# A change to a kernel

A Trainium2 kernel in raw Bass. Each change is traced through the code before it is run; then its result is given, and at the end why.

## The inputs

From the reference program:

~~~python
D_MODEL = 1024
BATCH = 1
SEQ = 128
DEPTH = 1
DEC_BATCH = 1
DEC_SEQ = 512
PAST_LEN = 128
GRID_W = 64
POS_BASE = 10000.0
N_DIR = 2
CONV_W = 4
LN_EPS = 1e-5
RMS_EPS = 1e-6
H_A = 4
DK_A = 128
DV_A = 128
QK_A = H_A * DK_A
W_A = H_A * DV_A
QKV_A = 2 * QK_A + W_A
CHUNK_A = 64
W_B = 512
NB_B = 4
BW_B = W_B // NB_B
LRU_C = 8.0
H_C = 4
DK_C = 128
DV_C = 128
QK_C = H_C * DK_C
W_C = H_C * DV_C
CHUNK_C = 64
N_GROUPS = 4
E_PER_GROUP = 8
N_EXPERTS = N_GROUPS * E_PER_GROUP
TOP_K = 2
D_EXPERT = 256
DN_ALPHA = (2 * DEPTH) ** 0.25
DN_BETA = (8 * DEPTH) ** -0.25
IN_SIZES = (QKV_A, W_B, W_A, N_DIR * H_A, N_DIR * H_A, W_B, QK_C, QK_C, W_C, W_C, N_DIR * H_C, N_DIR * H_C, 3 * D_MODEL)
N_IN = sum(IN_SIZES)
kernel_name = 'hybrid_bidir_deltanet_rglru_mlstm_hmoe_step'
~~~

The reference program's inputs, by name, type and shape:

~~~text
x_prompt: float32 [1, 128, 1024]
x_sample: float32 [1, 512, 1024]
state_delta: float32 [1, 1, 2, 4, 128, 128]
state_lru: float32 [1, 1, 2, 512]
state_mlstm_C: float32 [1, 1, 2, 4, 128, 128]
state_mlstm_n: float32 [1, 1, 2, 4, 128]
state_mlstm_m: float32 [1, 1, 2, 4]
c: float32 [1, 1024]
c_ctx: float32 [1024]
w_mod: float32 [1, 1024, 6144]
b_mod: float32 [1, 6144]
w_in: float32 [1, 1024, 8224]
conv_a: float32 [1, 4, 1536]
delta_a_log: float32 [1, 2, 4]
delta_dt_bias: float32 [1, 2, 4]
delta_norm: float32 [1, 128]
conv_b_w: float32 [1, 4, 512]
conv_b_b: float32 [1, 512]
lru_wa: float32 [1, 2, 4, 128, 128]
lru_ba: float32 [1, 2, 512]
lru_wx: float32 [1, 2, 4, 128, 128]
lru_bx: float32 [1, 2, 512]
lru_lambda: float32 [1, 2, 512]
mlstm_bi: float32 [1, 2, 4]
mlstm_bf: float32 [1, 2, 4]
mlstm_norm: float32 [1, 512]
w_pa: float32 [1, 512, 1024]
w_pb: float32 [1, 512, 1024]
w_pc: float32 [1, 512, 1024]
w_out: float32 [1, 1024, 1024]
ln1_g: float32 [1, 1024]
ln1_b: float32 [1, 1024]
ln2_g: float32 [1, 1024]
ln2_b: float32 [1, 1024]
w_rg: float32 [1, 1024, 4]
b_rg: float32 [1, 4]
w_re: float32 [1, 1024, 32]
b_re: float32 [1, 32]
w_e1: float32 [1, 32, 1024, 256]
w_e3: float32 [1, 32, 1024, 256]
w_e2: float32 [1, 32, 256, 1024]
~~~

## The kernel

This version passes the check below. Parts that the changes do not touch are left out, as marked.

~~~python
import math
import concourse.bass as bass
from concourse import mybir
F32 = mybir.dt.float32
I32 = mybir.dt.int32
ALU = mybir.AluOpType
ACT = mybir.ActivationFunctionType
AX = mybir.AxisListType.X
P = 128
D = 1024
KD = D // P
T_CTX, T_LAT = 128, 512
T = T_CTX + T_LAT
NT = T // P
H = 4
HD = 128
LN_EPS, RMS_EPS = 1e-5, 1e-6
ALPHA = 2.0 ** 0.25
NG, EPG = 4, 8
# ... lines 20 to 25 left out
C_ID, C_TRI, C_ONE, C_NEG, C_SU, C_IOTA, C_COL = 0, 128, 384, 512, 768, 896, 1536
# ... lines 27 to 31 left out
V_BMOD, V_CONVA, V_CONVB, V_CONVBB, V_BA, V_BX, V_LAM, V_DN, V_MN, V_SLRU, V_SN = 0, 48, 96, 112, 116, 124, 132, 140, 141, 145, 153
N_VEC = 161
R_ALOG, R_DT, R_BI, R_BF, R_M, R_BRG, R_BRE = 0, 8, 16, 24, 32, 40, 44
N_ROW = 76
RING = 2
# ... lines 37 to 43 left out
class Steps:
    def __init__(self, nc, name, labels):
        self.sem = nc.alloc_semaphore(name)
        self.at = {x: n + 1 for n, x in enumerate(labels)}
        self.n, self.count = 0, len(labels)
        assert len(self.at) == len(labels), name
    def step(self, *label):
        self.n += 1
        assert self.at[label] == self.n, (label, self.at[label], self.n)
        return self.sem
    def after(self, *label):
        return self.at[label]
# ... lines 56 to 60 left out
    def after(self, *label, turn):
        return (turn + 1) * self.count + self.at[label]
def program(nc, A, O, stop=99):
    cursor = [0]
    def sb(name, shape, dt=F32):
        n = 4
        for s in shape[1:]:
            n *= s
        off = cursor[0]
        cursor[0] = off + (n + 31) // 32 * 32
        assert cursor[0] <= 229344, (name, cursor[0])
        return nc.alloc_sbuf_tensor_at(name, list(shape), dt, offset=off)
    cursor[0] = (nc.sbuf_base + 63) // 64 * 64
    bank = [nc.alloc_psum_tensor(f"bank{i}", [P, 512], F32) for i in range(8)]
    def bc(ap, *shape):
        return ap.to_broadcast(list(shape))
    def heads(ap, n=HD):
        return ap.rearrange("p (h i) -> p h i", h=H)
    cst = sb("cst", [P, N_CONST])
    lev_off = cursor[0]
    cursor[0] += 7168
    cond = nc.alloc_sbuf_tensor_at("cond", [P, KD, 32], F32, offset=lev_off)
    vec = sb("vec", [P, N_VEC])
# ... lines 84 to 94 left out
    ones = cst[:, C_ONE:C_ONE + P]
# ... lines 96 to 106 left out
    def store(sp, out, in_):
        stores[0] += 16
        sp.dma_start(out, in_).then_inc(stored, 16)
# ... lines 110 to 119 left out
    base0 = cursor[0]
# ... lines 121 to 131 left out
    cursor[0] = w_small_off + KD * 32 * 4
# ... lines 133 to 259 left out
    cursor[0] = base0
# ... lines 261 to 339 left out
    with nc.Block("proj1", no_gpsimd_drain=True) as block:
# ... lines 341 to 370 left out
        def _(pe):
# ... lines 372 to 405 left out
            for m in range(5):
                block_ready(pe, m)
                for j in range(4):
# ... lines 409 to 412 left out
                    lat, ctx = bank[2 * (c % 2)], bank[2 * (c % 2) + 1]
# ... lines 414 to 432 left out
                            pe.wait_ge(v1.sem, v1.after("sm", 0))
# ... lines 434 to 442 left out
        def _(act):
# ... lines 444 to 447 left out
            act.wait_ge(v1.sem, v1.after("sm", 5))
            act.activation(spn[:], spn[:], ACT.Exp).then_inc(a1.step("sm", 0), 1)
            act.activation(smg[:, :, 0:8], smg[:, :, 0:8], ACT.Tanh, scale=0.5).then_inc(a1.step("sm", 1), 1)
            act.wait_ge(a1.sem, a1.after("sm", 0))
            act.activation(spn[:], spn[:], ACT.Ln, bias=col(E_ONE)).then_inc(a1.step("sm", 2), 1)
            for c in range(C1):
# ... lines 454 to 465 left out
                        act.wait_ge(v1.sem, v1.after("sm", 11))
# ... lines 467 to 475 left out
                lat = bank[2 * (c % 2)]
# ... lines 477 to 505 left out
        def _(dve):
# ... lines 507 to 513 left out
            dve.tensor_copy(smg[:], bank[6][:, 0:160].rearrange("p (t s) -> p t s", s=32)).then_inc(v1.step("sm", 0), 1)
            dve.wait_ge(v1.sem, v1.after("sm", 0))
# ... lines 516 to 521 left out
            dve.wait_ge(v1.sem, v1.after("sm", 2))
            dve.tensor_scalar(spx[:, 40:80], spx[:, 40:80], -1.0, None, ALU.mult).then_inc(v1.step("sm", 4), 1)
            dve.wait_ge(v1.sem, v1.after("sm", 4))
            dve.scalar_tensor_tensor(spn[:], spx[:], -1.0, spx[:], ALU.mult, ALU.min).then_inc(v1.step("sm", 5), 1)
            dve.wait_ge(a1.sem, a1.after("sm", 2))
            dve.scalar_tensor_tensor(spx[:], spx[:], 0.0, spn[:], ALU.max, ALU.add).then_inc(v1.step("sm", 6), 1)
            dve.wait_ge(v1.sem, v1.after("sm", 6))
# ... lines 529 to 532 left out
            dve.tensor_scalar(hn[:, 0, :], spx[:, 80:88], 2.0, None, ALU.mult).then_inc(v1.step("sm", 9), 1)
            dve.tensor_scalar(hn[:, 1, :], spx[:, 80:88], -4.0, None, ALU.mult).then_inc(v1.step("sm", 10), 1)
            dve.tensor_scalar(smg[:, :, 0:8], smg[:, :, 0:8], 0.5, 0.5, ALU.mult, ALU.add).then_inc(v1.step("sm", 11), 1)
# ... lines 536 to 621 left out
    cursor[0] = stage1_keep
    k_tm = sb("k_tm", [P, NT, H * HD])
    v_tm = sb("v_tm", [P, NT, H * HD])
    stage2_keep = cursor[0]
    gl = nc.alloc_sbuf_tensor_at("dl_gelu", [P, H, T], F32, offset=stage1_keep + NT * H * HD * 4)
# ... lines 627 to 633 stand in the diff
    w_, qk_, qd_, kd_ = (two(x) for x in ("dl_w", "dl_qk", "dl_qd", "dl_kd"))
    tmp = sb("dl_tmp", [P, 2, 240])
    cursor[0] = stage2_keep + 18432
    xb = nc.alloc_sbuf_tensor_at("dl_x", [P, 2, BS, BS], F32, offset=stage2_keep)
    xt = nc.alloc_sbuf_tensor_at("dl_xt", [P, 2, BS, BS], F32, offset=stage2_keep + 8192)
    dt_ = [two(f"dl_dt{b}") for b in range(2)]
    n_off = cursor[0]
    n_all = sb("dl_n", [P, NT, 2, H, P])
# ... lines 642 to 647 stand in the diff
    orms = nc.alloc_sbuf_tensor_at("dl_orms", [P, NT, H * P], F32, offset=n_off + NT * H * P * 4)
    qc_off = stage2_keep + 51584
    assert cursor[0] <= qc_off
# ... lines 651 to 662 stand in the diff
    x_dram = nc.dram_tensor("delta_x_blocks", (2, NT, H, 4, BS, BS), F32, kind="Internal").ap()
    xt_dram = nc.dram_tensor("delta_xt_blocks", (2, NT, H, 4, BS, BS), F32, kind="Internal").ap()
    got_s = nc.alloc_semaphore("got_delta_state")
    got_n = nc.alloc_semaphore("got_n_blocks")
# ... lines 667 to 677 left out
    DENSE = [("q", j) for j in range(4)] + [("k", j) for j in range(4)] + [("v", t) for t in range(NT)] + [("z", j) for j in range(4)]
    pd = Steps(nc, "qkvz_tensor", DENSE)
    ad = Steps(nc, "qkvz_scalar", DENSE)
# ... lines 681 to 702 left out
    lv += [("gl", 0), ("gl", 1), ("gl", 2), ("turn",)] + [(x, i) for i in range(1, BS - 1) for x in ("m", "c")] + [("one",), ("xt",)]
# ... lines 704 to 709 left out
        la += pair("egb", g) + pair("qdec", g) + pair("u", g) + ([("f5", g + 1)] + pair("vb", g + 1) + pair("kd", g + 1)
                                                                 + pair("dT", g + 1) + [("f6", g + 1)] if more else [])
        lv += pair("B", g) + pair("qd", g) + pair("qkm", g) + sil("a", g) + pair("s", g) + ([("x5", g + 1)] if more else []) + sil("b", g) + pair("o", g)
        lv += (pair("w", g + 1) + [("x6", g + 1)] if more else []) + sil("c", g)
# ... lines 714 to 720 stand in the diff
    p3, g3 = Steps(nc, "delta_tensor", lp), Steps(nc, "delta_gpsimd", lg)
    def dense_banks(n):
        if DENSE[n][0] == "z":
            return bank[0], bank[1]
# ... lines 725 to 730 left out
    with nc.Block("delta", no_gpsimd_drain=True) as block:
        @block.sync
        def _(sp):
# ... lines 734 to 751 left out
            def load_inverse(g):
                if g:
                    sp.wait_ge(g3.sem, g3.after("d", g, 1))
                else:
                    sp.wait_ge(g3.sem, g3.after("dt", 1, 1))
                for d in range(2):
                    t = tile_of(g, d)
                    for r in range(4):
                        b = slice(BS * r, BS * r + BS)
                        src = (x_dram if d else xt_dram)[d, t].rearrange("h r i j -> r i h j")[r]
                        sp.dma_start(heads(dt_[g % 2][d][:])[b, :, b], src).then_inc(got_d[g % 2], 16)
                    for r in ((1, 3) if d else (0, 2)):
                        b = slice(BS * r, BS * r + BS)
                        src = (xt_dram if d else x_dram)[d, t].rearrange("h r i j -> r i h j")[r]
                        sp.dma_start(heads(dd_[d][:])[b, :, b], src).then_inc(got_d[g % 2], 16)
# ... lines 767 to 783 left out
        def _(pe):
            def dense_units():
                for n, (kind, j) in enumerate(DENSE):
                    if kind == "z":
                        if j:
                            pe.wait_ge(v3.sem, v3.after("sil", j - 1))
                        else:
                            pe.wait_ge(got_z, 16)
                            pe.wait_ge(ad.sem, ad.after("v", NT - 1))
                        slot = 0
                    else:
# ... lines 795 to 798 left out
                        if n >= 2:
                            pe.wait_ge(ad.sem, ad.after(*DENSE[n - 2]))
                    lat, ctx = dense_banks(n)
                    for k in range(KD):
# ... lines 803 to 809 left out
                        if k == KD - 1:
                            mm.then_inc(pd.step(kind, j), 1)
# ... lines 812 to 818 left out
            def hd(t, h):
                return t[:, P * h:P * h + P]
# ... lines 821 to 840 left out
                        pe.wait_ge(v3.sem, v3.after("A", t - 1, d))
# ... lines 842 to 990 left out
            def gate_unit(j):
# ... lines 992 to 998 left out
                lat, ctx = bank[2 * (j % 2)], bank[2 * (j % 2) + 1]
# ... lines 1000 to 1004 left out
            def square_sum(t):
# ... lines 1006 to 1011 left out
                pe.matmul(r_bank(n % 2)[:, :], ones, osq[:, t, :], start=True, stop=True).then_inc(p3.step("rms", t), 1)
# ... lines 1013 to 1017 left out
            for t in range(NT):
                if t >= 2:
                    pe.wait_ge(v3.sem, v3.after("kt", t - 2))
                else:
                    pe.wait_ge(v3.sem, v3.after("o", NT - 1, 1))
                    pe.wait_ge(ad.sem, ad.after("k", 3))
                for h in range(H):
                    mm = pe.transpose(hd(o_bank(t % 2), h), kc[:, h, tok(t)], ident)
# ... lines 1026 to 1028 left out
        def _(act):
            def evac(*slot):
                for n in finished[slot]:
                    kind, j = DENSE[n]
                    lat, ctx = dense_banks(n)
                    act.wait_ge(pd.sem, pd.after(kind, j))
                    if kind == "z":
# ... lines 1036 to 1042 stand in the diff
                        act.activation(to[:, j, 0:P], ctx[:, 0:P], ACT.Copy, scale=scale).then_inc(ad.step(kind, j), 1)
            def hs(t, h):
                return t[:, P * h:P * h + P]
            def weigh(g):
                for d in range(2):
# ... lines 1048 to 1053 left out
                    for h in range(H):
                        ins = act.activation(hs(w_[d], h), hs(v_tm[:, t, :], h), ACT.Copy, scale=smg[:, t, 4 * d + h:4 * d + h + 1])
                    ins.then_inc(a3.step("vb", g, d), 1)
                for d in range(2):
# ... lines 1058 to 1060 left out
                    for h in range(H):
                        at = 80 + 20 * d + 4 * t + h
# ... lines 1063 to 1082 left out
                    act.wait_ge(v3.sem, v3.after("A", t, d))
# ... lines 1084 to 1096 left out
            for t in range(NT):
                act.wait_ge(p3.sem, p3.after("v", t))
                act.activation(v_tm[:, t, :], bank[4 + t % 4][:, :], ACT.Copy).then_inc(a3.step("v", t), 1)
            evac("sub")
            act.wait_ge(v3.sem, v3.after("norm", QUERIES[-1]))
            for t in range(NT):
                act.wait_ge(p3.sem, p3.after("k", t))
                act.activation(k_tm[:, t, :], bank[4 + t % 4][:, :], ACT.Copy).then_inc(a3.step("k", t), 1)
            weigh(0)
            def fold(x, g):
                act.wait_ge(p3.sem, p3.after(x, g))
                act.activation(f_[:].rearrange("p d h c -> p (d h c)"), bx[:, :], ACT.Copy).then_inc(a3.step(x, g), 1)
            def turned(g):
                for d in range(2):
                    act.wait_ge(p3.sem, p3.after("dT", g, d))
                    act.activation(dd_[d][:], (bx, by)[d][:, :], ACT.Copy).then_inc(a3.step("dT", g, d), 1)
# ... lines 1113 to 1119 left out
            for g in range(NT):
# ... lines 1121 to 1130 left out
                for d in range(2):
# ... lines 1132 to 1134 left out
                    act.activation(u_[d][:], r_bank(d)[:, :], ACT.Copy).then_inc(a3.step("u", g, d), 1)
# ... lines 1136 to 1148 left out
            for n, t in enumerate(DONE):
                act.wait_ge(p3.sem, p3.after("rms", t))
                act.activation(orms[:, t, :], r_bank(n % 2)[:, :], ACT.Ln, scale=1.0 / HD, bias=col(E_RMS)).then_inc(a3.step("oln", t), 1)
# ... lines 1152 to 1154 left out
            for j in range(4):
                act.wait_ge(p3.sem, p3.after("og", j))
                lat, ctx = bank[2 * (j % 2)], bank[2 * (j % 2) + 1]
                act.activation(og[:, j, P:T], lat[:, :], ACT.Tanh, scale=0.5)
                act.activation(og[:, j, 0:P], ctx[:, 0:P], ACT.Tanh, scale=0.5).then_inc(a3.step("og", j), 1)
        @block.gpsimd
        def _(pool):
            pool.memset(dd_[0][:], 0.0).then_inc(g3.step("d", 0, 0), 1)
            for d in range(2):
# ... lines 1164 to 1169 stand in the diff
                if g > 1:
                    for d in range(2):
                        pool.wait_ge(p3.sem, p3.after("u", g - 2, d))
                        pool.memset(dt_[g % 2][d][:], 0.0).then_inc(g3.step("dt", g, d), 1)
                pool.wait_ge(p3.sem, p3.after("x6", g - 1))
                for d in range(2):
                    pool.memset(dd_[d][:], 0.0).then_inc(g3.step("d", g, d), 1)
        @block.vector
        def _(dve):
# ... lines 1179 to 1194 left out
            def gcol(t, d, h):
                at = 20 * d + 4 * t + h
# ... lines 1197 to 1210 left out
            for t in range(NT):
                if t + 1 < NT:
                    arg(t + 1)
                for d in range(2):
                    dve.wait_ge(p3.sem, p3.after("kk", t))
                    dve.wait_ge(a3.sem, a3.after("dec", t, d))
                    for h in range(H):
                        at = 20 * d + 4 * t + h
# ... lines 1219 to 1240 left out
            dve.memset(xb[0:NB, :, :, :].rearrange("p d i j -> p d (i j)")[:, :, 0:BS * BS:BS + 1], 1.0).then_inc(v3.step("one"), 1)
            dve.wait_ge(v3.sem, v3.after("one"))
# ... lines 1243 to 1261 left out
            def weighted(g):
                for d in range(2):
# ... lines 1264 to 1266 left out
                    for h in range(H):
                        at = 40 + 20 * d + 4 * t + h
                        ins = dve.scalar_tensor_tensor(hs(w_[d], h), hs(r_bank(d), h), nbx[:, at:at + 1], hs(w_[d], h), ALU.mult, ALU.add)
                    ins.then_inc(v3.step("w", g, d), 1)
            def silu_z(*slot):
                for n in finished[slot]:
                    kind, j = DENSE[n]
                    if kind == "z":
                        dve.wait_ge(ad.sem, ad.after("z", j))
# ... lines 1276 to 1281 left out
            for g in range(NT):
# ... lines 1283 to 1293 left out
                for d in range(2):
                    dve.wait_ge(a3.sem, a3.after("egb", g, d))
                    dve.tensor_tensor(heads(qd_[d][:]), heads(qd_[d][:]), qkv[:, 0:4, ctok(tile_of(g, d))], ALU.mult).then_inc(v3.step("qd", g, d), 1)
# ... lines 1297 to 1303 left out
                for d in range(2):
                    t = tile_of(g, d)
                    dve.wait_ge(p3.sem, p3.after("kdu", g, d))
                    for h in range(H):
                        at = 40 + 8 * t + 4 * d + h
# ... lines 1309 to 1313 left out
                for d in range(2):
                    t = tile_of(g, d)
                    dve.wait_ge(p3.sem, p3.after("o", g, d))
                    if t in seen:
                        if (g, d) == (0, 1):
                            dve.wait_ge(v3.sem, v3.after("o", 0, 0))
                        dve.tensor_tensor(yC[:, :, tok(t)], yC[:, :, tok(t)], heads(o_bank(d)[:, :]), ALU.add).then_inc(v3.step("o", g, d), 1)
                    else:
                        dve.tensor_copy(yC[:, :, tok(t)], heads(o_bank(d)[:, :])).then_inc(v3.step("o", g, d), 1)
# ... lines 1323 to 1327 left out
            for t in DONE:
                dve.wait_ge(a3.sem, a3.after("ors", t))
                o_, z_ = yC[:, :, tok(t)], yA[:, :, tok(t)]
                dve.scalar_tensor_tensor(o_, o_, vec[:, V_DN:V_DN + 1], heads(orms[:, t, :]), ALU.mult, ALU.mult).then_inc(v3.step("on", t), 1)
# ... lines 1332 to 1339 left out
    if stop <= 4:
        return dict(locals())
    AB, W_BR = 2 * KD, (KD + 4) * P
    ring_off = base0 - RING * 4096 * 4
# ... lines 1344 to 1353 stand in the diff
    sm = two("ml_sm", 48)
    nst, mst = two("ml_n", 4), two("ml_m", 4)
    X_AMAX, X_MLOC, X_M, X_MEND, X_E, X_DEN, X_NDEN = 4, 8, 12, 16, 20, 36, 40
    E_WINT, E_EMT, E_WTOK, E_SINT = 20, 24, 28, 32
    fc = sb("ml_fc", [P, 80])
    aa = sb("ml_a", [P, 2, NT, 4])
    st6 = sb("st6", [P, NT * H, 6])
    mv6 = sb("mv6", [P, NT, H, 2])
    rs6 = sb("rs6", [P, NT, H])
    mrt = sb("mrt", [64, P])
# ... lines 1364 to 1370 stand in the diff
    mrd = nc.dram_tensor("mod_rows", (64, P), F32, kind="Internal").ap()
    got_c = nc.alloc_semaphore("got_mlstm_state")
    got_ab = [nc.alloc_semaphore(f"got_ab{i}") for i in range(3)]
    got_wc = [nc.alloc_semaphore(f"got_c{i}") for i in range(3)]
    got_wo = nc.alloc_semaphore("got_w_out")
# ... lines 1376 to 1385 stand in the diff
    v6 = Steps(nc, "mlstm_norm_vector", [("stat", t, h) for t in NORM_T for h in range(H)] + [("mv", t, h) for t in NORM_T for h in range(H)]
               + [("rec",)] + [("norm", t) for t in NORM_T] + [("y", t) for t in NORM_T])
    p6 = Steps(nc, "mlstm_norm_tensor", [("t", t) for t in NORM_T])
    a6, g6 = Steps(nc, "mlstm_norm_scalar", [("sqrt",)]), Steps(nc, "mlstm_norm_gpsimd", [("og",)])
    p7 = Steps(nc, "merge_ab_tensor", [(x, i) for i in range(AB) for x in ("gate", "proj")])
    a7 = Steps(nc, "merge_ab_scalar", [("sg", i, x) for i in range(AB) for x in ("ctx", "lat")])
    v7 = Steps(nc, "merge_ab_vector", [x for i in range(AB) for x in [("ctx", i), ("lat", i)] + ([("sum", i)] if i % 2 else [])])
    p8c = Steps(nc, "merge_c_tensor", [("gate", 0)] + [x for j in range(KD) for x in ([("gate", j + 1)] if j + 1 < KD else []) + [("proj", j)]])
    a8c = Steps(nc, "merge_c_scalar", [("sg", j) for j in range(KD)])
    v8c = Steps(nc, "merge_c_vector", [(x, j) for j in range(KD) for x in ("pr", "sum")])
    LOOP = 2 * NT
    def pb(d):
        return bank[2 * d]
# ... lines 1399 to 1404 stand in the diff
            def load_ab(i):
                if i >= 3:
                    sp.wait_ge(p7.sem, p7.after("proj", i - 3))
# ... lines 1408 to 1416 left out
                load_ab(i)
            sp.wait_ge(v5.sem, v5.after("mrt"))
            sp.dma_start(mrd, mrt[:]).then_inc(mod_sent, 16)
# ... lines 1420 to 1431 stand in the diff
            for d in range(2):
                sp.wait_ge(p5.sem, p5.after("qc", NT - 1, d))
            load_c(0)
# ... lines 1435 to 1451 left out
        def _(pe):
            def hd(t, h):
                return t[:, P * h:P * h + P]
            def gate(i):
                if i:
                    pe.wait_ge(a7.sem, a7.after("sg", i - 1, "lat"))
# ... lines 1458 to 1465 left out
            def proj(i):
                if i:
                    pe.wait_ge(v7.sem, v7.after("lat", i - 1))
# ... lines 1469 to 1476 left out
            pe.wait_ge(v5.sem, v5.after("half"))
# ... lines 1478 to 1480 left out
            pe.matmul(tiny[:, 40:80], ones, smg[:, :, 24:32], start=True, stop=True).then_inc(p5.step("pre"), 1)
            for g in range(NT):
                for d in range(2):
                    if g:
                        pe.wait_ge(v5.sem, v5.after("t2", g - 1, d))
# ... lines 1486 to 1489 left out
                    mm.then_inc(p5.step("arow", g, d), 1)
                for d in range(2):
                    ts = tok(tile_of(g, d))
                    if g:
                        pe.wait_ge(v5.sem, v5.after("c1", g - 1, d))
                    else:
                        pe.wait_ge(v5.sem, v5.after("mrt"))
                    for h in range(H):
                        mm = pe.matmul(hd(pb(d), h), qc[:, h, ts], kc[:, h, ts], start=True, stop=True)
                    mm.then_inc(p5.step("qk", g, d), 1)
                gate(2 * g)
                for d in range(2):
                    pe.wait_ge(v5.sem, v5.after("pm", g, d))
                    for h in range(H):
                        mm = pe.transpose(hd(qb(d), h), hd(am_[d], h), ident)
                    mm.then_inc(p5.step("pt", g, d), 1)
                proj(2 * g)
                for d in range(2):
                    ts = tok(tile_of(g, d))
                    if g == 0:
                        pe.wait_ge(v5.sem, v5.after("z", 5))
                        pe.wait_ge(v5.sem, v5.after("fc"))
                    elif g == 1:
# ... lines 1513 to 1539 stand in the diff
                pe.wait_ge(v6.sem, v6.after("norm", t))
                if t >= 4:
                    pe.wait_ge(v6.sem, v6.after("y", t - 4))
                else:
                    pe.wait_ge(v5.sem, v5.after("c1", NT - 1, 1))
                    pe.wait_ge(v5.sem, v5.after("t2", NT - 1, 1))
                for h in range(H):
                    mm = pe.transpose(bank[t % 4][:, P * h:P * h + P], h_f[:, t, P * h:P * h + P], ident)
                mm.then_inc(p6.step("t", t), 1)
# ... lines 1549 to 1555 stand in the diff
                if i == AB - 2:
                    norm_turn(NT - 1)
            def gate_c(j):
                s_, x = j % 2, (j + 1) % 3
# ... lines 1560 to 1562 left out
                elif j == 1:
                    pe.wait_ge(a7.sem, a7.after("sg", AB - 1, "lat"))
# ... lines 1565 to 1571 left out
            def proj_c(j):
# ... lines 1573 to 1575 left out
                elif j == 1:
                    pe.wait_ge(v7.sem, v7.after("lat", AB - 1))
# ... lines 1578 to 1587 left out
        def _(act):
            def squash(i):
                act.wait_ge(p7.sem, p7.after("gate", i))
                if i >= 2:
                    act.wait_ge(v7.sem, v7.after("lat", i - 2))
                act.activation(sg[:, i % 2, 0:P], bank[7][:, 0:P], ACT.Tanh, scale=0.5).then_inc(a7.step("sg", i, "ctx"), 1)
                act.activation(sg[:, i % 2, P:T], bank[5][:, :], ACT.Tanh, scale=0.5).then_inc(a7.step("sg", i, "lat"), 1)
            for g in range(NT):
                for d in range(2):
                    act.wait_ge(v5.sem, v5.after("e4", g, d))
                    act.activation(sm[d][:, X_E:X_E + 16], sm[d][:, X_E:X_E + 16], ACT.Exp).then_inc(a5.step("e", g, d), 1)
                for d in range(2):
                    act.wait_ge(v5.sem, v5.after("sub", g, d))
                    act.activation(am_[d][:], am_[d][:], ACT.Exp).then_inc(a5.step("pm", g, d), 1)
                squash(2 * g)
                for d in range(2):
                    act.wait_ge(p5.sem, p5.after("pt", g, d))
                    if g:
                        act.wait_ge(p5.sem, p5.after("pv", g - 1, d))
                    act.activation(pt_[d][:], qb(d)[:, :], ACT.Copy).then_inc(a5.step("pt", g, d), 1)
                for d in range(2):
                    act.wait_ge(a5.sem, a5.after("e", g, d))
                    if g:
                        act.wait_ge(p5.sem, p5.after("cu", g - 1, d))
# ... lines 1612 to 1620 left out
            for j in range(KD):
# ... lines 1622 to 1625 left out
                else:
                    act.wait_ge(v7.sem, v7.after("lat", AB - 2 + j))
# ... lines 1628 to 1630 left out
        def _(dve):
            s4 = lambda d, x: sm[d][:, x:x + 4]
            mTk = lambda k: mT[k // 4][:, k % 4, :]
            def product(i):
                ctx = bank[7] if i < LOOP else tiny
                dst = pr if i % 2 else acc
                dve.wait_ge(p7.sem, p7.after("proj", i))
                dve.wait_ge(a7.sem, a7.after("sg", i, "lat"))
# ... lines 1639 to 1641 left out
                dve.scalar_tensor_tensor(dst[:, P:T], sg[:, i % 2, P:T], 1.0, bank[6][:, :], ALU.add, ALU.mult).then_inc(v7.step("lat", i), 1)
                if i % 2:
                    dve.wait_ge(v7.sem, v7.after("lat", i))
                    dve.tensor_tensor(mTk(i // 2), acc[:], pr[:], ALU.add).then_inc(v7.step("sum", i), 1)
            dve.tensor_scalar(modc[:, 16:24, :], modc[:, 16:24, :], 0.5, None, ALU.mult).then_inc(v5.step("half"), 1)
            dve.wait_ge(p5.sem, p5.after("pre"))
# ... lines 1648 to 1654 stand in the diff
            for d in range(2):
                dve.tensor_tensor(aa[:, d, :, :], smg[:, :, 16 + 4 * d:20 + 4 * d], fc[:, 20 * d:20 * d + 20].rearrange("p (t h) -> p t h", h=H),
                                  ALU.subtract).then_inc(v5.step("a", d), 1)
            def fcol(g, d):
                at = 20 * d + 4 * tile_of(g, d)
                return fc[:, at:at + 4]
            def ftot(g, d):
                at = 40 + 8 * tile_of(g, d) + 4 * d
                return fc[:, at:at + 4]
            for g in range(NT):
                for d in range(2):
                    dve.wait_ge(p5.sem, p5.after("arow", g, d))
                    dve.tensor_reduce(s4(d, X_AMAX), heads(qb(d)[:, :]), AX, ALU.max).then_inc(v5.step("amax", g, d), 1)
                for d in range(2):
                    if g:
                        dve.wait_ge(p5.sem, p5.after("pt", g - 1, d))
                    dve.tensor_tensor(heads(am_[d][:]), heads(qb(d)[:, :]), bc(neg[d].unsqueeze(1), P, H, P),
                                      ALU.add).then_inc(v5.step("am", g, d), 1)
                for d in range(2):
                    dve.wait_ge(v5.sem, v5.after("am", g, d))
                    dve.tensor_reduce(s4(d, X_MLOC), heads(am_[d][:]), AX, ALU.max).then_inc(v5.step("mloc", g, d), 1)
                for d in range(2):
                    dve.wait_ge(v5.sem, v5.after("mloc", g, d))
                    dve.tensor_tensor(s4(d, X_M), s4(d, X_MLOC), mst[d][:], ALU.max).then_inc(v5.step("M", g, d), 1)
                for d in range(2):
                    dve.tensor_tensor(s4(d, X_MEND), s4(d, X_AMAX), mst[d][:], ALU.max).then_inc(v5.step("Mend", g, d), 1)
                for d in range(2):
                    dve.wait_ge(v5.sem, v5.after("Mend", g, d))
                    dve.tensor_tensor(s4(d, E_WINT), mst[d][:], s4(d, X_M), ALU.subtract).then_inc(v5.step("e1", g, d), 1)
# ... lines 1684 to 1686 left out
                for d in range(2):
                    dve.tensor_tensor(s4(d, E_WTOK), aa[:, d, tile_of(g, d), :], s4(d, X_MEND), ALU.subtract).then_inc(v5.step("e3", g, d), 1)
                for d in range(2):
                    dve.tensor_tensor(s4(d, E_SINT), mst[d][:], s4(d, X_MEND), ALU.subtract).then_inc(v5.step("e4", g, d), 1)
                for d in range(2):
                    dve.wait_ge(v5.sem, v5.after("e4", g, d))
                    dve.tensor_tensor(mst[d][:], ftot(g, d), s4(d, X_MEND), ALU.add).then_inc(v5.step("mnew", g, d), 1)
                for d in range(2):
                    dve.tensor_tensor(heads(am_[d][:]), heads(am_[d][:]), bc(s4(d, X_M).unsqueeze(2), P, H, P),
                                      ALU.subtract).then_inc(v5.step("sub", g, d), 1)
                for d in range(2):
                    dve.wait_ge(a5.sem, a5.after("pm", g, d))
                    dve.wait_ge(p5.sem, p5.after("qk", g, d))
                    dve.tensor_tensor(am_[d][:], am_[d][:], pb(d)[:, :], ALU.mult).then_inc(v5.step("pm", g, d), 1)
                for d in range(2):
                    dve.wait_ge(v5.sem, v5.after("pm", g, d))
                    dve.tensor_reduce(s4(d, X_DEN), heads(am_[d][:]), AX, ALU.add).then_inc(v5.step("dsum", g, d), 1)
                product(2 * g)
# ... lines 1705 to 1732 stand in the diff
                for d in range(2):
                    dve.wait_ge(v5.sem, v5.after("den2", g, d))
                    dve.tensor_tensor(s4(d, X_DEN), s4(d, X_DEN), s4(d, E_EMT), ALU.max).then_inc(v5.step("den3", g, d), 1)
                for d in range(2):
                    dve.wait_ge(v5.sem, v5.after("den3", g, d))
                    dve.reciprocal(s4(d, X_DEN), s4(d, X_DEN)).then_inc(v5.step("rden", g, d), 1)
                for d in range(2):
# ... lines 1740 to 1755 stand in the diff
                for h in range(H):
                    dve.bn_stats(st6[:, H * t + h, :], h_f[:, t, P * h:P * h + P]).then_inc(v6.step("stat", t, h), 1)
            for t in NORM_T:
                for h in range(H):
# ... lines 1760 to 1763 left out
            def norm(t):
                dve.wait_ge(v6.sem, v6.after("rec"))
                for h in range(H):
                    x = h_f[:, t, P * h:P * h + P]
                    ins = dve.tensor_scalar(x, x, mv6[:, t, h, 0:1], rs6[:, t, h:h + 1], ALU.subtract, ALU.mult)
                ins.then_inc(v6.step("norm", t), 1)
            def gated(t):
                dve.wait_ge(g6.sem, g6.after("og"))
                dve.wait_ge(p6.sem, p6.after("t", t))
                for h in range(H):
                    ins = dve.scalar_tensor_tensor(yC[:, h, tok(t)], bank[t % 4][:, P * h:P * h + P], vec[:, V_MN + h:V_MN + h + 1],
# ... lines 1775 to 1802 left out
    cursor[0] = stage5_keep
# ... lines 1804 to 1840 left out
    with nc.Block("out", no_gpsimd_drain=True) as block:
# ... lines 1842 to 1916 left out
        def _(dve):
            half = lambda f: slice(512 * f, 512 * f + 512)
# ... lines 1919 to 1949 left out
                dve.wait_ge(v8.sem, v8.after("t1", t))
# ... lines 1951 to 1979 left out
    cursor[0] = route_base
# ... lines 1981 to 2012 left out
    cursor[0] = low_off + 8192
# ... lines 2014 to 2044 left out
    with nc.Block("route", no_gpsimd_drain=True) as block:
# ... lines 2046 to 2088 left out
        def _(dve):
# ... lines 2090 to 2098 left out
            lg, le = lgt[:, :, 0:NG], lgt[:, :, NG:].rearrange("p t (g e) -> p t g e", g=NG)
# ... lines 2100 to 2180 left out
            dve.tensor_tensor(more[:, 2, :], more[:, 1, :], more[:, 0, :], ALU.subtract).then_inc(v9.step("before"), 1)
# ... lines 2182 to 2331 left out
    def pe_units(pe):
# ... lines 2333 to 2369 left out
        def ffn2(n, halves=2):
# ... lines 2371 to 2376 left out
            for f in range(2):
                for k in range(2):
                    for hs, w in parts(n):
                        at = D * k + 512 * f
# ... lines 2381 to 2553 left out
    cursor[0] = rows_off + 2 * D * 4
# ... lines 2555 to 2623 left out
def host_layout(i):
# ... lines 2625 to 2636 left out
    at = {0: 1536, 1: 2576, 2: 0, 3: 512, 4: 1024, 5: 3088, 6: 3600, 7: 4112, 8: 2048, 9: 4624}
# ... lines 2638 to 2689 left out
OUTPUTS = {"lru": (P, 8), "delta": (2, P, H * HD), "mc": (2, P, H * HD), "mn": (2, P, H), "mm": (8,), "y": (T, D)}
def build(nc, shapes, stop=99):
    A = {n: nc.dram_tensor(f"in_{n}", s, mybir.dt.from_np(d), kind="ExternalInput").ap() for n, (s, d) in shapes.items()}
    O = {n: nc.dram_tensor(f"out_{n}", s, F32, kind="ExternalOutput").ap() for n, s in OUTPUTS.items()}
# ... lines 2694 to 2708 left out
~~~

## The check

Each version is built for the chip and then run in the instruction-level simulator with its race detector on. The run must end, and the outputs must be finite and agree with the reference within bounds. A version can fail by a data race, a semaphore race, a deadlock, NaN or inf, wrong values, a read of memory that it has not written, or a refusal by the build. The simulator fills memory that was never written with NaN and refuses most reads of bytes that still belong to an earlier tile.

## Change 1, to the kernel above

~~~diff
--- before.py
+++ after.py
@@ -627,7 +627,7 @@
     HC = CW // 2
     KEYS, QUERIES = [4, 5, 6, 7], [0, 1, 2, 3]
     BS, NB = 32, 4 * H * NT
-    ring_hole = base0 - 4096 * 4 + NT * H * HD * 4
+    ring_hole = base0 - 4096 * 4 + NT * H * (HD + 4) * 4
     cursor[0] = stage2_keep
     def two(name, w=H * HD):
         return [sb(f"{name}{d}", [P, w]) for d in range(2)]
@@ -642,6 +642,7 @@
     rs_last = nc.alloc_sbuf_tensor_at("dl_rs", [P, CW], F32, offset=cursor[0])
     rs = [xc[:, i, :] for i in range(3)] + [rs_last[:]] + [xc[:, i, :] for i in range(4)]
     f_ = sb("dl_f", [P, 2, H, 64])
+    u1_off = cursor[0]
     cursor[0] += 2048
     nbx = sb("dl_nb", [P, 80])
     osq = nc.alloc_sbuf_tensor_at("dl_osq", [P, NT, H * P], F32, offset=n_off)
@@ -651,12 +652,13 @@
     cursor[0] = qc_off
     qc = sb("qc", [P, H, T])
     kc = nc.alloc_sbuf_tensor_at("kc", [P, H, T], F32, offset=base0 + 8 * CW * 4)
-    vc_tm = nc.alloc_sbuf_tensor_at("vc_tm", [P, NT, H * HD], F32, offset=base0 - 4096 * 4)
+    HN = HD + 4
+    vc_tm = nc.alloc_sbuf_tensor_at("vc_tm", [P, NT, H, HN], F32, offset=base0 - 4096 * 4)
     s_ = [nc.alloc_sbuf_tensor_at(f"dl_s{d}", [P, H * HD], F32, offset=lev_off + 2048 * d) for d in range(2)]
-    dd_ = [nc.alloc_sbuf_tensor_at(f"dl_d{d}", [P, H * HD], F32, offset=(lev_off + 4096, ring_hole + 4096)[d]) for d in range(2)]
+    dd_ = [nc.alloc_sbuf_tensor_at(f"dl_d{d}", [P, H * HD], F32, offset=(lev_off + 4096, ring_hole + 2048)[d]) for d in range(2)]
     gx = nc.alloc_sbuf_tensor_at("dl_gx", [P, 120], F32, offset=lev_off + 6144)
     eg = nc.alloc_sbuf_tensor_at("dl_eg", [P, 120], F32, offset=lev_off + 6656)
-    u_ = [nc.alloc_sbuf_tensor_at(f"dl_u{d}", [P, H * HD], F32, offset=ring_hole + 2048 * d) for d in range(2)]
+    u_ = [nc.alloc_sbuf_tensor_at(f"dl_u{d}", [P, H * HD], F32, offset=(ring_hole, u1_off)[d]) for d in range(2)]
     og = nc.alloc_sbuf_tensor_at("og", [P, H, T], F32, offset=base0)
     kc_tm = nc.alloc_sbuf_tensor_at("kc_tm", [P, NT, H * HD], F32, offset=stage1_keep)
     n_dram = nc.dram_tensor("delta_n_blocks", (NT, 2, H, 4, BS, BS), F32, kind="Internal").ap()
@@ -714,7 +716,7 @@
     lp += [("og", 0)] + [("rms", t) for t in DONE] + [("og", 1), ("og", 2)] + [("kt", t) for t in range(NT)] + [("og", 3)]
     la += [("osq", t) for t in DONE] + [("oln", t) for t in DONE] + [("ors", t) for t in DONE] + [("og", j) for j in range(4)]
     lv += [x for t in DONE for x in (("on", t), ("oz", t))] + [("kt", t) for t in range(NT)]
-    lg = [("d", 0, 0)] + [("dt", 0, d) for d in range(2)] + [("d", 0, 1)] + [("dt", 1, d) for d in range(2)]
+    lg = [("d", 0, 0)] + [("dt", 0, d) for d in range(2)] + [("d", 0, 1), ("one",)] + [("dt", 1, d) for d in range(2)]
     for g in range(1, NT):
         lg += (pair("dt", g) if g > 1 else []) + pair("d", g)
     v3, a3 = Steps(nc, "delta_vector", lv), Steps(nc, "delta_scalar", la)
@@ -1036,7 +1038,7 @@
                         act.activation(yA[:, j, P:T], lat[:, :], ACT.Tanh, scale=0.5)
                         act.activation(yA[:, j, 0:P], ctx[:, 0:P], ACT.Tanh, scale=0.5).then_inc(ad.step(kind, j), 1)
                     elif kind == "v":
-                        act.activation(vc_tm[:, j, :], lat[:, :], ACT.Copy).then_inc(ad.step(kind, j), 1)
+                        act.activation(vc_tm[:, j, :, 0:HD], heads(lat[:, :]), ACT.Copy).then_inc(ad.step(kind, j), 1)
                     else:
                         to, scale = (qc, 1.0) if kind == "q" else (kc, HD ** -0.5)
                         act.activation(to[:, j, P:T], lat[:, :], ACT.Copy, scale=scale)
@@ -1164,6 +1166,7 @@
                 pool.memset(dt_[0][d][:], 0.0).then_inc(g3.step("dt", 0, d), 1)
             pool.wait_ge(pd.sem, pd.after("k", 3))
             pool.memset(dd_[1][:], 0.0).then_inc(g3.step("d", 0, 1), 1)
+            pool.memset(vc_tm[:, :, :, HD:HN], 1.0).then_inc(g3.step("one"), 1)
             for d in range(2):
                 pool.memset(dt_[1][d][:], 0.0).then_inc(g3.step("dt", 1, d), 1)
             for g in range(1, NT):
@@ -1344,10 +1347,11 @@
     mT = [nc.alloc_sbuf_tensor_at(f"mT{i}", [P, 4, T], F32, offset=o) for i, o in enumerate((ring_off, stage1_keep + NT * H * HD * 4))]
     rows_off = ring_off + 20480
     w_ab = [nc.alloc_sbuf_tensor_at(f"w_ab{i}", [P, KD + 4, P], F32, offset=o) for i, o in enumerate(
-        (ring_off + 10240, ring_off + 16384 + 10240, base0 + 10240))]
+        (ring_off + 10240, stage2_keep + 45248, base0 + 10240))]
     cursor[0] = stage2_keep
     h_f = sb("h_f", [P, NT, H * HD])
-    am_, pt_, kw_, t1_, c_ = (two(x) for x in ("ml_am", "ml_pt", "ml_kw", "ml_t1", "ml_c"))
+    am_, pt_, kw_ = (two(x) for x in ("ml_am", "ml_pt", "ml_kw"))
+    t1_, c_ = ([sb(f"{x}{d}", [P, H, HN]) for d in range(2)] for x in ("ml_t1", "ml_c"))
     w_out = nc.alloc_sbuf_tensor_at("w_out", [P, KD, D], F32, offset=stage2_keep)
     cursor[0] = max(cursor[0], stage2_keep + KD * D * 4)
     stage5_keep = cursor[0]
@@ -1364,7 +1368,7 @@
     sg = sb("sg", [P, 2, T])
     pr = sb("pr", [P, T])
     acc = sb("acc", [P, T])
-    assert cursor[0] <= qc_off
+    assert cursor[0] <= stage2_keep + 45248 and stage2_keep + 45248 + 6144 <= qc_off
     w_c = [nc.alloc_sbuf_tensor_at(f"w_c{i}", [P, KD + 4, P], F32, offset=o) for i, o in enumerate(
         (ring_off + 10240, qc_off, base0 + 8 * CW * 4))]
     rows = nc.alloc_sbuf_tensor_at("rows", [P, 4, 2, D], F32, offset=rows_off)
@@ -1376,10 +1380,12 @@
     got_rows = nc.alloc_semaphore("got_mod_rows")
     mod_sent = nc.alloc_semaphore("mod_rows_sent")
     lv5 = both("amax", "am", "mloc", "M", "Mend", "e1", "e2", "e3", "e4", "mnew", "sub", "pm", "dsum",
-               "t1", "den", "c0", "n0", "t2", "n1", "c1", "nden", "den2", "den3", "rden", "h")
+               "t1", "c0", "t2", "c1", "nden", "den2", "den3", "rden", "h")
     lv5 = [y for x in lv5 for y in ([x, ("hsum",) + x[1:]] if x[0] == "h" and (x[1] > 2 or x[1:] == (0, 1)) else [x])]
-    tile1 = [i for i, x in enumerate(lv5) if x[1] == 1][0]
-    v5 = Steps(nc, "mlstm_vector", [("half",), ("mrt",), ("z", 0), ("z", 1), ("z", 2), ("z", 3), ("z", 4), ("z", 5), ("fc",), ("a", 0), ("a", 1)]
+    at = lv5.index(("c1", 0, 1)) + 1
+    lv5[at:at] = [("nout", 0), ("nout", 1)]
+    tile1 = [i for i, x in enumerate(lv5) if len(x) == 3 and x[1] == 1][0]
+    v5 = Steps(nc, "mlstm_vector", [("half",), ("mrt",), ("z", 0), ("z", 2), ("z", 3), ("z", 5), ("fc",), ("a", 0), ("a", 1)]
                + lv5[:tile1] + [("init", 0), ("init", 1), ("init", 2), ("init", 3)] + lv5[tile1:])
     a5, p5 = Steps(nc, "mlstm_scalar", both("e", "pm", "pt", "kw")), Steps(nc, "mlstm_tensor", [("pre",)] + both("arow", "qk", "pt", "qc", "pv", "cu"))
     NORM_T = range(NT)
@@ -1399,6 +1405,12 @@
     def qb(d):
         return bank[2 * d + 1]
     tiny = bank[4]
+    def wide(d):
+        return pb(d)[:, 0:3 * HN].rearrange("p (h i) -> p h i", i=HN)
+    def fourth(d):
+        return tiny[:, HN * d:HN * d + HN]
+    def with_sum(d, h):
+        return (wide(d)[:, h, :] if h < 3 else fourth(d))[:, 0:HD + 1]
     with nc.Block("mlstm", no_gpsimd_drain=True) as block:
         @block.sync
         def _(sp):
@@ -1420,12 +1432,13 @@
             load_ab(3)
             for d in range(2):
                 sp.wait_ge(v5.sem, v5.after("c1", 0, d))
-                store(sp, O["mc"][d], c_[d][:])
+                store(sp, heads(O["mc"][d]), c_[d][:, :, 0:HD])
+                sp.wait_ge(v5.sem, v5.after("nout", d))
                 store(sp, O["mn"][d], nst[d][:])
                 store(sp, O["mm"][4 * d:4 * d + 4].rearrange("(a b) -> a b", a=1), mst[d][0:1, :])
             sp.wait_ge(stored, stores[0])
             for d in range(2):
-                sp.dma_start(c_[d][:], A["s_mc"][d]).then_inc(got_c, 16)
+                sp.dma_start(c_[d][:, :, 0:HD], heads(A["s_mc"][d])).then_inc(got_c, 16)
             sp.wait_ge(got_c, 32)
             for i in range(4, AB):
                 load_ab(i)
@@ -1513,27 +1526,23 @@
                         pe.wait_ge(got_c, 32)
                         pe.wait_ge(v5.sem, v5.after("init", 3))
                     if g:
-                        pe.wait_ge(v5.sem, v5.after("n1", g - 1, 1))
+                        pe.wait_ge(v5.sem, v5.after("c1", g - 1, 1))
                     for h in range(H):
-                        pe.matmul(hd(pb(d), h), qc[:, h, ts], hd(c_[d], h), start=True, stop=True)
-                    for h in range(H):
-                        mm = pe.matmul(tiny[:, 16 + 4 * d + h:17 + 4 * d + h], qc[:, h, ts], nst[d][:, h:h + 1], start=True, stop=True)
+                        mm = pe.matmul(with_sum(d, h), qc[:, h, ts], c_[d][:, h, 0:HD + 1], start=True, stop=True)
                     mm.then_inc(p5.step("qc", g, d), 1)
                 for d in range(2):
                     t = tile_of(g, d)
                     pe.wait_ge(a5.sem, a5.after("pt", g, d))
                     for h in range(H):
-                        mm = pe.matmul(hd(qb(d), h), hd(pt_[d], h), vc_tm[:, t, P * h:P * h + P], start=True, stop=True)
+                        mm = pe.matmul(hd(qb(d), h), hd(pt_[d], h), vc_tm[:, t, h, 0:HD], start=True, stop=True)
                     mm.then_inc(p5.step("pv", g, d), 1)
                 gate(2 * g + 1)
                 for d in range(2):
                     t = tile_of(g, d)
                     pe.wait_ge(a5.sem, a5.after("kw", g, d))
-                    pe.wait_ge(v5.sem, v5.after("den", g, 1))
+                    pe.wait_ge(v5.sem, v5.after("t1", g, 1))
                     for h in range(H):
-                        pe.matmul(hd(pb(d), h), hd(kw_[d], h), vc_tm[:, t, P * h:P * h + P], start=True, stop=True)
-                    for h in range(H):
-                        mm = pe.matmul(tiny[:, 24 + 4 * d + h:25 + 4 * d + h], hd(kw_[d], h), ones[:, 0:1], start=True, stop=True)
+                        mm = pe.matmul(with_sum(d, h), hd(kw_[d], h), vc_tm[:, t, h, 0:HD + 1], start=True, stop=True)
                     mm.then_inc(p5.step("cu", g, d), 1)
                 proj(2 * g + 1)
             def norm_turn(t):
@@ -1549,7 +1558,7 @@
             for i in range(LOOP, AB):
                 gate(i)
                 if i == LOOP:
-                    pe.wait_ge(v5.sem, v5.after("n1", NT - 1, 1))
+                    pe.wait_ge(v5.sem, v5.after("c1", NT - 1, 1))
                 proj(i)
                 if LOOP < i < AB - 1:
                     norm_turn(i - LOOP - 1)
@@ -1648,7 +1657,6 @@
             dve.tensor_copy(mrt[:], bank[0][0:64, 0:P]).then_inc(v5.step("mrt"), 1)
             for d in range(2):
                 dve.memset(c_[d][:], 0.0).then_inc(v5.step("z", 3 * d), 1)
-                dve.memset(nst[d][:], 0.0).then_inc(v5.step("z", 3 * d + 1), 1)
                 dve.memset(mst[d][:], 0.0).then_inc(v5.step("z", 3 * d + 2), 1)
             dve.tensor_copy(fc[:], tiny[:, 0:80]).then_inc(v5.step("fc"), 1)
             dve.wait_ge(v5.sem, v5.after("fc"))
@@ -1705,28 +1713,31 @@
                 for d in range(2):
                     dve.wait_ge(p5.sem, p5.after("qc", g, d))
                     dve.wait_ge(a5.sem, a5.after("e", g, d))
-                    dve.tensor_tensor(heads(t1_[d][:]), heads(pb(d)[:, :]), bc(s4(d, E_WINT).unsqueeze(2), P, H, HD),
+                    dve.tensor_tensor(t1_[d][:, 0:3, 0:HD + 1], wide(d)[:, :, 0:HD + 1], bc(sm[d][:, E_WINT:E_WINT + 3].unsqueeze(2), P, 3, HD + 1), ALU.mult)
+                dve.wait_ge(p5.sem, p5.after("qc", g, 1))
+                for d in range(2):
+                    dve.tensor_scalar(t1_[d][:, 3, 0:HD + 1], fourth(d)[:, 0:HD + 1], sm[d][:, E_WINT + 3:E_WINT + 4], None,
                                       ALU.mult).then_inc(v5.step("t1", g, d), 1)
-                dve.wait_ge(p5.sem, p5.after("qc", g, 1))
-                for d in range(2):
-                    dve.tensor_tensor(s4(d, X_NDEN), tiny[:, 16 + 4 * d:20 + 4 * d], s4(d, E_WINT), ALU.mult).then_inc(v5.step("den", g, d), 1)
-                for d in range(2):
-                    dve.tensor_tensor(heads(c_[d][:]), heads(c_[d][:]), bc(s4(d, E_SINT).unsqueeze(2), P, H, HD),
+                for d in range(2):
+                    dve.tensor_tensor(c_[d][:, :, 0:HD + 1], c_[d][:, :, 0:HD + 1], bc(s4(d, E_SINT).unsqueeze(2), P, H, HD + 1),
                                       ALU.mult).then_inc(v5.step("c0", g, d), 1)
-                for d in range(2):
-                    dve.tensor_tensor(nst[d][:], nst[d][:], s4(d, E_SINT), ALU.mult).then_inc(v5.step("n0", g, d), 1)
                 for d in range(2):
                     dve.wait_ge(p5.sem, p5.after("pv", g, d))
                     dve.wait_ge(v5.sem, v5.after("t1", g, d))
-                    dve.tensor_tensor(t1_[d][:], t1_[d][:], qb(d)[:, :], ALU.add).then_inc(v5.step("t2", g, d), 1)
-                for d in range(2):
-                    dve.wait_ge(p5.sem, p5.after("cu", g, 1))
-                    dve.wait_ge(v5.sem, v5.after("n0", g, d))
-                    dve.tensor_tensor(nst[d][:], nst[d][:], tiny[:, 24 + 4 * d:28 + 4 * d], ALU.add).then_inc(v5.step("n1", g, d), 1)
-                for d in range(2):
-                    dve.tensor_tensor(c_[d][:], c_[d][:], pb(d)[:, :], ALU.add).then_inc(v5.step("c1", g, d), 1)
-                for d in range(2):
-                    dve.tensor_tensor(s4(d, X_DEN), s4(d, X_DEN), s4(d, X_NDEN), ALU.add).then_inc(v5.step("nden", g, d), 1)
+                    dve.tensor_tensor(t1_[d][:, :, 0:HD], t1_[d][:, :, 0:HD], heads(qb(d)[:, :]), ALU.add).then_inc(v5.step("t2", g, d), 1)
+                for d in range(2):
+                    dve.wait_ge(p5.sem, p5.after("cu", g, d))
+                    dve.wait_ge(v5.sem, v5.after("c0", g, d))
+                    dve.tensor_tensor(c_[d][:, 0:3, 0:HD + 1], c_[d][:, 0:3, 0:HD + 1], wide(d)[:, :, 0:HD + 1], ALU.add)
+                dve.wait_ge(p5.sem, p5.after("cu", g, 1))
+                for d in range(2):
+                    dve.tensor_tensor(c_[d][:, 3, 0:HD + 1], c_[d][:, 3, 0:HD + 1], fourth(d)[:, 0:HD + 1], ALU.add).then_inc(v5.step("c1", g, d), 1)
+                if g == 0:
+                    for d in range(2):
+                        dve.wait_ge(v5.sem, v5.after("c1", 0, d))
+                        dve.tensor_copy(nst[d][:], c_[d][:, :, HD]).then_inc(v5.step("nout", d), 1)
+                for d in range(2):
+                    dve.tensor_tensor(s4(d, X_DEN), s4(d, X_DEN), t1_[d][:, :, HD], ALU.add).then_inc(v5.step("nden", g, d), 1)
                 for d in range(2):
                     dve.wait_ge(v5.sem, v5.after("nden", g, d))
                     dve.scalar_tensor_tensor(s4(d, X_DEN), s4(d, X_DEN), -1.0, s4(d, X_DEN), ALU.mult, ALU.max).then_inc(v5.step("den2", g, d), 1)
@@ -1740,16 +1751,16 @@
                     t = tile_of(g, d)
                     again = g > 2 or (g, d) == (0, 1)
                     dve.wait_ge(v5.sem, v5.after("rden", g, d))
-                    out = t1_[d][:] if again else h_f[:, t, :]
-                    dve.tensor_tensor(heads(out), heads(t1_[d][:]), bc(s4(d, X_DEN).unsqueeze(2), P, H, HD), ALU.mult).then_inc(v5.step("h", g, d), 1)
+                    value = t1_[d][:, :, 0:HD]
+                    dve.tensor_tensor(value if again else heads(h_f[:, t, :]), value, bc(s4(d, X_DEN).unsqueeze(2), P, H, HD), ALU.mult).then_inc(v5.step("h", g, d), 1)
                     if again:
                         dve.wait_ge(v5.sem, v5.after("h", g, d))
-                        dve.tensor_tensor(h_f[:, t, :], h_f[:, t, :], t1_[d][:], ALU.add).then_inc(v5.step("hsum", g, d), 1)
+                        dve.tensor_tensor(heads(h_f[:, t, :]), heads(h_f[:, t, :]), value, ALU.add).then_inc(v5.step("hsum", g, d), 1)
                 product(2 * g + 1)
                 if g == 0:
                     dve.wait_ge(got_c, 32)
                     for d in range(2):
-                        dve.tensor_copy(nst[d][:], vec[:, V_SN + 4 * d:V_SN + 4 * d + 4]).then_inc(v5.step("init", 2 * d), 1)
+                        dve.tensor_copy(c_[d][:, :, HD], vec[:, V_SN + 4 * d:V_SN + 4 * d + 4]).then_inc(v5.step("init", 2 * d), 1)
                         dve.tensor_copy(mst[d][:], row[:, R_M + 4 * d:R_M + 4 * d + 4]).then_inc(v5.step("init", 2 * d + 1), 1)
             dve.wait_ge(v5.sem, v5.after("hsum", NT - 1, 1))
             for t in NORM_T:
~~~

### Trace

1. The diff, hunk by hunk.
 - `ring_hole` moves up for rows of HD+4; `u1_off` names the 2048-byte gap after `f_`.
 - `vc_tm` becomes [P,5,4,132]; `dd_[1]` and `u_` move.
 - `lg` gains `("one",)`; the `v` evacuation becomes 4 heads of 128; Pool memsets columns 128:132 to 1.0.
 - `w_ab[1]` moves to stage2_keep+45248; `t1_`, `c_` become [P,4,132]; the assert changes.
 - `lv5` loses den, n0, n1 and gains `nout`; z 1 and z 4 go.
 - `wide` is 396 columns of banks 0 and 2; `fourth` is columns 0:132 and 132:264 of bank 4.
 - The sync block stores and reloads `c_[:, :, 0:HD]`; PE does 129-column matmuls; the DVE chain and init are rewritten.

2. Ring bytes. `vc_tm` takes 5*4*132*4 = 10560 from base0-16384, ending at base0-5824, which is the new `ring_hole`. `u_[0]` is base0-5824..-3776 and `dd_[1]` base0-3776..-1728. They neither overlap nor leave the ring slot.

3. Does `u_[1]` hit something live? The stage counts 16384 for w/qk/qd/kd and 1920 for tmp, then resets to 18432. `dt_` reaches 26624, `n_all` 47104, `f_` 49152, so `u_[1]` is 49152..51200 and `nbx` starts at 51200. `osq` and `orms` end at 47104. Only `rs_last`, starting at 47104, can reach it; it is `rs[3]`. Before writing `k_tm`, and so before any `u`, ACT runs `act.wait_ge(v3.sem, v3.after("norm", QUERIES[-1]))`, which is norm 3. That closes it.

4. Who writes the ones before PE reads them, and can the memset land on live weights? It follows `pool.wait_ge(pd.sem, pd.after("k", 3))`, the same gate that frees `dd_[1]` in that slot. The evacuation writes only 0:128 of each head and the memset 128:132, so order between them is irrelevant. The block has `no_gpsimd_drain=True`, so completion needs a waiter: `load_inverse(0)` waits on `g3.after("dt", 1, 1)`, a count that includes `one`. The list order d(0,1), one, dt(1,0) matches the code. Within Pool nothing reads another core's bytes here.

5. Stage 5 bytes, since the assert is tight. `h_f` 10240; six buffers of 2048 give 22528; four of 4*132*4 = 2112 give 30976. The max with 32768 gives 32768. `sm` 384: 33152. `nst`, `mst` 4*32: 33280. `fc` 320: 33600. `aa` 160: 33760. `st6` 480: 34240. `mv6` 160: 34400. `rs6` 96: 34496. `mrt` 512: 35008. `sg` 5120: 40128. `pr` and `acc` 2560 each: 45248. The assert holds with equality, and 45248+6144 = 51392 is below 51584, the offset of `qc`. So `w_ab[1]` touches neither `acc` nor `qc`. The delta tiles it covers (`n_all` and `orms` tails, `rs_last`, `f_`, `u_[1]`, part of `nbx`) have no printed reader in the mlstm block. `w_out` ends at 32768.
 The old `w_ab[1]` started at byte 10240 of `vc_tm`'s slot and would now overlap 320 bytes of it; the move avoids that.

6. Step order of v5. z 0, 2, 3, 5 come from `3 * d` and `3 * d + 2`. Per g the list now reads dsum, t1, c0, t2, c1, nden, and the code issues the same. For g=0, `nout` 0 and 1 are inserted after ("c1",0,1), matching the `if g == 0` loop. `tile1` filters on length 3, so ("nout",1) is not taken for tile 1. The init steps still sit before tile 1. The printed waits on den and n1 are all replaced.

7. PSUM shapes. Head 2 writes columns 264:393 of its bank, inside 512. `fourth(1)` writes 132:261 of bank 4. Does `start=True` on one matmul damage another's result? The Trainium skill's PSUM page says it clears written bits over the bank and quadrants, not data; each group here is one matmul, and nothing accumulates afterwards. The 129-column moving operand is within 512 columns.

8. Bank 4 over time. At g=0 PE waits "z" 5 and "fc" before qc(0,0), so `fc`'s copy of `tiny[:, 0:80]` is done. DVE reads `fourth` only after `qc(g,1)`. Cu(g,0) overwrites bank 0 and bank 4 only after `t1(g,1)`, whose increment sits on the last `fourth` read. The uncounted wide reads precede it on strict-FIFO DVE; could their completion lag? The DVE page says a next op not held may start before the pipe drains, but the counted writes follow two wide reads and a `fourth` op on the same lanes, and `weighted` uses the same last-instruction increment. PE's overwrite also has another semaphore hop. This is accepted as in-order completion.

9. Banks 0 and 2. DVE c1 part one for d=0 reads bank 0 after cu(g,0) while PE writes bank 2 and bank 4: separate banks. It reads bank 4 only after cu(g,1). At g+1, `qk(g+1,0)` waits c1(g,0), counted after both wide reads. `qc(g+1)` waits c1(g,1), so bank 4 is read. After the last g, `proj(10)` puts its context part in `tiny` after c1(4,1), and `norm_turn` waits c1 and t2 of the last tile. No collision is found.

10. DVE dependences. t2 reads t1 after `wait t1(g,d)`; c1 reads `c_` after `wait c0(g,d)`; the two c1 parts are disjoint (heads 0:3, head 3). Does nden read stale data now that the den wait is gone? It needs `t1_[..., HD]` and X_DEN from dsum. The t2 loop waited t1 for both d, and that count lies beyond dsum. t2 writes only 0:HD, so the sum column is intact. c0(g+1) follows a wait on qc(g+1,1), which itself required c1(g,1).

11. State turnaround at g=0. `nout` waits c1(0,d) and copies column HD to `nst`; sync waits nout before storing `mn`. Init writes column HD after `got_c` 32, which follows `stored`; the reload touches 0:HD only. PE at g=1 waits got_c 32 and init 3. Both column groups are owned before the read, and `nst` is not written again. Columns 129:132 of `t1_` are never read.

12. Values and liveness. Column 128 of kw^T times [v,1] is the old normalizer sum; column 128 of q times [C,n] is the old q·n, scaled by the same E_WINT; c0 scales n by E_SINT. PE cu waits t1, t1 waits qc, c1 waits cu: no cycle. Each new DVE op has at most one PSUM tensor input, in fp32.

13. Weighing. No fault is found. The riskiest new access is PE's read of the ones column; it is closed by `pd.after("k", 3)` before the write and `g3.after("dt", 1, 1)` after it. Second is the relocated `w_ab[1]`, closed by the byte total 45248. Omitted lines that touch `vc_tm` or the old gap are the remaining doubt. The forecast is a pass.

Verdict before the run: it passes the check (chance of passing: 86 in 100).

### Result

The version passed the check. It also gave the right result on a Trainium2 chip.

## Why change 1 passed

A near version failed with a data race:

~~~text
PsumBankConflict: PSUM bank conflict (core 0): DVE READ(bank4) and the earlier PE WRITE(bank4) both use PSUM bank 4, partitions 0-31, and nothing orders them: the earlier instruction is PE instruction #1537 and engine DVE is only synchronized with PE instructions through #1533.
Prior Instruction I-4072 :  PE Matmult out=[dt.float32@bank4_set+132:[[512, 128], [1, 129]]] in=[dt.float32@ml_c1_3899_set+396:[[528, 128], [1, 129]], dt.float32@qc_1572_set+1920:[[2560, 128], [1, 128]]] start_tensor_calc=True stop_tensor_calc=True tile_size=(128, 128) tile_position=(0, 0)  update:S[mlstm_tensor]++1
[cut]
~~~

From that version to this one:

~~~diff
--- before.py
+++ after.py
@@ -1715,4 +1715,6 @@
                     dve.wait_ge(a5.sem, a5.after("e", g, d))
                     dve.tensor_tensor(t1_[d][:, 0:3, 0:HD + 1], wide(d)[:, :, 0:HD + 1], bc(sm[d][:, E_WINT:E_WINT + 3].unsqueeze(2), P, 3, HD + 1), ALU.mult)
+                dve.wait_ge(p5.sem, p5.after("qc", g, 1))
+                for d in range(2):
                     dve.tensor_scalar(t1_[d][:, 3, 0:HD + 1], fourth(d)[:, 0:HD + 1], sm[d][:, E_WINT + 3:E_WINT + 4], None,
                                       ALU.mult).then_inc(v5.step("t1", g, d), 1)
@@ -1728,4 +1730,6 @@
                     dve.wait_ge(v5.sem, v5.after("c0", g, d))
                     dve.tensor_tensor(c_[d][:, 0:3, 0:HD + 1], c_[d][:, 0:3, 0:HD + 1], wide(d)[:, :, 0:HD + 1], ALU.add)
+                dve.wait_ge(p5.sem, p5.after("cu", g, 1))
+                for d in range(2):
                     dve.tensor_tensor(c_[d][:, 3, 0:HD + 1], c_[d][:, 3, 0:HD + 1], fourth(d)[:, 0:HD + 1], ALU.add).then_inc(v5.step("c1", g, d), 1)
                 if g == 0:
~~~

The easiest break is bank 4, which `fourth(0)` (columns 0:132) and `fourth(1)` (columns 132:264) share. The columns are disjoint, but the Trainium skill's PSUM page states that TensorE and VectorE must not be in one bank and quadrant at once, whatever the address. The message applies the same rule: both "use PSUM bank 4, partitions 0-31, and nothing orders them".

The near version read `fourth(d)` inside the loop that waits, of PE's steps, only for `p5.after("qc", g, d)`. For d = 0, PE may still be writing `fourth(1)`. The message names that write: output `bank4_set+132`, inputs `ml_c1` at +396 (head 3 of 132) and `qc` at +1920 (head 3 of 640), so it is the last `qc` matmul of direction 1. DVE was synchronized through #1533, four matmuls before #1537. The DVE instruction is not printed; likely it is the `tensor_scalar` on `fourth(0)`.

The passing version splits the loop and puts `dve.wait_ge(p5.sem, p5.after("qc", g, 1))` before any `fourth` read. The wide reads stay early, because bank 0 and bank 2 belong to one direction each. The wait on `cu` of (g, 1) guards the same shape in the update; that fault alone was not run. In the other direction, PE waits `t1` and `c1` of direction 1 before it writes bank 4 again.

The trace in hindsight. The forecast was right. Steps 8 and 9 decided it: "DVE reads `fourth` only after `qc(g,1)`", and bank 4 is read in the update only after `cu(g,1)`. Those are the two waits that the near version lacks. The byte totals recount: `vc_tm` is 10560, the stage ends at 45248, the moved `w_ab[1]` ends at 51392 below 51584, and `u_[1]` is 49152 to 51200. Step 3 leaned on the left-out value of `CW` for the reach of `rs_last`, and step 8 accepted in-order DVE completion for the uncounted wide reads without a page line that settles it; the check's pass raises no objection to either, and the chip run gave the right result without proving those orders.

To carry over. When a change packs results of two directions into one PSUM bank and quadrant, check that every vector read of either part is ordered against each matmul into that bank and quadrant, since disjoint columns do not separate the engines.
